# A change to a kernel

A Trainium2 kernel in raw Bass. Each change is traced through the code before it is run; then its result is given, and at the end why.

## The inputs

From the reference program:

~~~python
D_MODEL = 2048
BATCH = 1
SEQ = 256
DEPTH = 1
CONV_DIM = D_MODEL
CONV_WIDTH = 3
GDN_K_HEADS = 16
GDN_V_HEADS = 32
GDN_K_DIM = D_MODEL // GDN_K_HEADS
GDN_V_DIM = D_MODEL // GDN_V_HEADS
GDN_QK_WIDTH = GDN_K_HEADS * GDN_K_DIM
GDN_V_WIDTH = GDN_V_HEADS * GDN_V_DIM
GDN_CONV_WIDTH = 4
GDN_CHUNK = 64
FOX_HEADS = 16
FOX_DIM = D_MODEL // FOX_HEADS
FOX_WIDTH = FOX_HEADS * FOX_DIM
Q_BLOCK = 128
D_FF = 4 * D_MODEL
LN_EPS = 1e-5
NORM_EPS = 1e-6
DEEPNORM_ALPHA = (2 * DEPTH) ** 0.25
DEEPNORM_BETA = (8 * DEPTH) ** -0.25
SPLIT_SIZES = (CONV_DIM, CONV_DIM, CONV_DIM,
               GDN_QK_WIDTH, GDN_QK_WIDTH, GDN_V_WIDTH, GDN_V_WIDTH,
               GDN_V_HEADS, GDN_V_HEADS,
               FOX_WIDTH, FOX_WIDTH, FOX_WIDTH, FOX_HEADS,
               D_MODEL, D_MODEL, D_MODEL)
IN_WIDTH = sum(SPLIT_SIZES)
kernel_name = 'hybrid_conv_gdn_fox_gated_merge_deepnorm_adaln'
~~~

The reference program's inputs, by name, type and shape:

~~~text
x: float32 [1, 256, 2048]
c: float32 [1, 2048]
w_ada: float32 [1, 2048, 12288]
b_ada: float32 [1, 12288]
w_in: float32 [1, 2048, 26704]
conv_w: float32 [1, 3, 2048]
gdn_conv_w: float32 [1, 4, 6144]
gdn_a_log: float32 [1, 32]
gdn_dt_bias: float32 [1, 32]
gdn_norm_w: float32 [1, 64]
fox_f_bias: float32 [1, 16]
w_branch_a: float32 [1, 2048, 2048]
w_branch_b: float32 [1, 2048, 2048]
w_branch_c: float32 [1, 2048, 2048]
w_o: float32 [1, 2048, 2048]
ln1_g: float32 [1, 2048]
ln1_b: float32 [1, 2048]
w_ff1: float32 [1, 2048, 8192]
w_ff2: float32 [1, 8192, 2048]
ln2_g: float32 [1, 2048]
ln2_b: float32 [1, 2048]
~~~

## The kernel

This version passes the check below. Parts that the changes do not touch are left out, as marked.

~~~python
import concourse.bass as bass
from concourse import mybir
from contextlib import ExitStack
import math
F32 = mybir.dt.float32
F32R = mybir.dt.float32r
ALU = mybir.AluOpType
ACT = mybir.ActivationFunctionType
P = 128
S = 256
MT = S // P
D = 2048
KT = D // P
NC = 512
NCH = D // NC
BPC = NC // P
UK = 2
UPJ = KT // UK
RAWS = 4
PARTS = 4
FENCES = 4
LEAD = 3
DFF = 4 * D
VH = 32
DV = D // VH
CH = 64
NCK = S // CH
FH = 16
KPC = BPC
VPC = NC // DV
PAIRS = KPC // 2
LEVELS = 5
TAPS_A, TAPS_G = 3, 4
LN_EPS, NORM_EPS = 1e-5, 1e-6
LOG_TERMS = 8
ALPHA = 2.0 ** 0.25
BIG = 1e30
NMOD = 6 * NCH
NMOD_FIRST = 2 * NCH
OFF_CB, OFF_CC, OFF_CH = 0, D, 2 * D
OFF_GQ, OFF_GK, OFF_GV, OFF_GZ = 3 * D, 4 * D, 5 * D, 6 * D
OFF_BA = 7 * D
OFF_FQ = 7 * D + 2 * VH
OFF_FK, OFF_FV, OFF_F = OFF_FQ + D, OFF_FQ + 2 * D, OFF_FQ + 3 * D
OFF_MA = OFF_F + FH
NSM = 2 * VH + FH
MAIN_JOBS = (OFF_GQ, OFF_GK, OFF_GV, OFF_GZ, OFF_FQ, OFF_FK, OFF_FV, OFF_CC, OFF_CH, OFF_CB)
J_GQ, J_GK, J_GV, J_GZ, J_FQ, J_FK, J_FV, J_CC, J_CH, J_CB = range(10)
MAIN_UNITS = len(MAIN_JOBS) * UPJ
MODS = (NMOD - NMOD_FIRST) // NCH
MAIN_RAW = MAIN_UNITS + MODS * UPJ
MOD_AFTER = (*range(3, 11), 15, 16, 24, 25, *range(35, 43), *range(49, 61))
R_MAIN = NMOD_FIRST * UPJ
R_MERGE = R_MAIN + NCH * MAIN_RAW
R_OUT = R_MERGE + 3 * NCH * 2 * UPJ
R_FF = R_OUT + NCH * UPJ
J_MERGE = NCH * len(MAIN_JOBS)
J_OUT = J_MERGE + 3 * NCH * 2
J_FF = J_OUT + NCH
FFQ = DFF // D
FF_JOBS = 2 * NCH
MOD_BANK = (0, 0, 3, 3)
def mod_after(u):
    return MOD_AFTER.index(u) if u in MOD_AFTER else None
def raw_place(u):
    return u + sum(mod_after(v) is not None for v in range(min(u, MAIN_UNITS)))
def plain_place(u):
    return u
class Signal:
    def __init__(self, sem, per):
        self.sem, self.per, self.made = sem, per, 0
    def value(self, i, k):
        return i * self.per + k
class Order:
    def __init__(self, eng, sem):
        self.eng, self.sem, self.base, self.i, self.pad, self.n, self.last = eng, sem, 0, 0, 0, 0, None
    def begin(self, i, pad):
        self.i, self.pad, self.n, self.last = i, pad, 0, None
    def do(self, ins, sig=None, k=None):
        if sig is None:
            self.n += 1
            ins.then_inc(self.sem, 1)
            self.last = (self.sem, self.i * self.pad + (self.base + self.n))
        else:
            sig.made += 1
            ins.then_inc(sig.sem, 1)
            self.last = (sig.sem, sig.value(self.i, k))
    def do_count(self, ins, sem, value):
        ins.then_inc(sem, 1)
        self.last = (sem, value)
    def after(self):
        if self.last is not None:
            self.eng.wait_ge(self.last[0], self.last[1])
            self.last = None
    def end(self, passes=1):
        assert self.n <= self.pad, (self.n, self.pad)
        self.after()
        if self.n:
            self.eng.wait_ge(self.sem, self.i * self.pad + (self.base + self.n))
        if self.pad > self.n:
            self.eng.sem_inc(self.sem, self.pad - self.n)
        self.base += passes * self.pad
        self.i = 0
def layer_program(nc, x, c, w_ada, b_ada, w_in, conv_w, gdn_conv_w, gdn_a_log, gdn_dt_bias,
# ... lines 105 to 107 left out
    with ctx:
        base = (nc.sbuf_base + 31) // 32 * 32
        top = [0]
        def sb(name, shape, dt=F32, at=None):
            size = (4 * math.prod(shape[1:]) + 31) // 32 * 32
            if at is None:
                at = top[0]
                top[0] += size
            assert base + at + size <= nc.sbuf_usable_end, (name, at, size, nc.sbuf_usable_end)
            return nc.alloc_sbuf_tensor_at(name, shape, dt, offset=base + at)
        def flat(t):
            return t[:, :, :].rearrange("p a b -> p (a b)")
# ... lines 120 to 125 left out
        QC = sb("QC", [P, BPC, S])
        KC = sb("KC", [P, BPC, S])
        VC = sb("VC", [P, BPC, S])
        FV = VC[:, :, :].rearrange("p (m b) s -> p m (b s)", m=MT)
        SZ = sb("SZ", [P, MT, NC])
        ktok = sb("ktok", [P, MT, NC])
        vtok = sb("vtok", [P, MT, NC])
        FQ = sb("FQ", [P, BPC, S])
        FK = sb("FK", [P, BPC, S])
        at0 = top[0]
        X = [dict() for _ in range(2)]
        for e in range(2):
# ... lines 138 to 145 left out
            X[e]["O1"] = X[e]["V"][:, 0, :]
        y_at = top[0]
        yT = [sb(f"y_{b}_T", [P, KT, S]) for b in "abc"]
        ident = sb("ident", [P, P])
        ones = sb("ones", [P, P])
        upper = sb("upper", [P, P])
        chunk_upper = sb("chunk_upper", [P, P])
        level_mask = sb("level_mask", [P, LEVELS + 1, P])
        causal_big = sb("causal_big", [P, P])
        mod = sb("mod", [P, 6 * KT])
        bada = sb("bada", [P, 6 * KT])
        c_act = sb("c_act", [P, KT])
        lnc_at = top[0]
        top[0] += 4 * 2 * KT
        cwg = sb("cwg", [P, TAPS_G, 3 * KT])
        cwa = sb("cwa", [P, TAPS_A, KT])
# ... lines 162 to 165 left out
        cur = sb("cur", [P, 5, MT, VPC])
        cur_cd = sb("cur_cd", [P, NCK, VPC])
        cur_f = sb("cur_f", [P, MT, KPC])
        cur_cwg = sb("cur_cwg", [P, 3, TAPS_G, BPC])
        cur_cwa = sb("cur_cwa", [P, TAPS_A, BPC])
        eps_b = sb("eps_b", [P, 3])
        fmax = sb("fmax", [P, 2, MT * KPC])
        rms = sb("rms", [P, MT * VPC])
        macc = sb("macc", [P, 2, NC])
        stage = sb("stage", [P, MT, NC])
        chunk_ones = sb("chunk_ones", [P, P], at=top[0] - 4 * MT * NC)
        half_rows = sb("half_rows", [P, 2, P], at=top[0] - 4 * MT * NC + 4 * P)
        SC = sb("SC", [P, KPC, 3 * P], at=at0)
        BI = sb("BI", [P, KPC, 3 * P], at=at0 + 4 * KPC * 3 * P)
        PT = sb("PT", [P, KPC, 3 * P], at=at0 + 8 * KPC * 3 * P)
        osq = [X[1]["T"], X[1]["TT"]]
        norm_tmp = [flat(X[e][n]) for n in ("B", "T") for e in range(2)]
        x_sb = sb("x_sb", [P, MT, D], at=y_at)
        uT = sb("uT", [P, KT, S], at=y_at + 16384)
# ... lines 185 to 188 left out
        lnc = sb("lnc", [P, 2, KT], at=lnc_at)
        log_s = sb("log_s", [P, MT, NSM], at=tmp_at)
        log_s2 = sb("log_s2", [P, MT, NSM], at=tmp_at + 4 * MT * NSM)
        gpar = sb("gpar", [P, 2 * VH + FH], at=y_at + 41984)
        z_hi = sb("z_hi", [P, KT, S], F32R, at=tmp_at)
        z_lo = sb("z_lo", [P, KT, S], F32R, at=tmp_at + 16384)
        merged = sb("merged", [P, MT, D], at=tmp_at + 32768)
        sig = sb("sig", [P, MT, NC], at=tmp_at + 49152)
        gated = sb("gated", [P, MT, NC], at=tmp_at + 53248)
        x1 = sb("x1", [P, MT, D], at=y_at)
        xr = sb("xr", [P, MT, D], at=y_at + 16384)
        gate_b = sb("gate_b", [P, D], at=y_at + 32768)
        ln_g = sb("ln_g", [P, D], at=y_at + 40960)
        ln_b = sb("ln_b", [P, D], at=tmp_at + 49152)
        gate2_b = sb("gate2_b", [P, D], at=tmp_at + 32768)
        ff_part = sb("ff_part", [P, MT, NC], at=tmp_at + 32768 + 8192)
        stats = sb("stats", [P, MT, NCH, 6], at=tmp_at + 57344)
        aggr = sb("aggr", [P, MT, 2], at=tmp_at + 57344 + 256)
        rstd = sb("rstd", [P, MT], at=tmp_at + 57344 + 288)
        acc = [ctx.enter_context(nc.psum_tensor(f"acc{p}", [P, MT, NC], F32)) for p in range(2)]
        bank = [ctx.enter_context(nc.psum_tensor(f"bank{p}", [P, NC], F32)) for p in range(4)]
        def signal(name, per=1):
            return Signal(ctx.enter_context(nc.semaphore(name)), per)
        raw_ready = [signal(f"raw_ready{s}") for s in range(RAWS)]
        raw_free, hi_ready, lo_ready, units_used = (
            signal(n) for n in ("raw_free", "hi_ready", "lo_ready", "units_used"))
        acc_free = [signal(f"acc_free{p}") for p in range(2)]
        own = {n: ctx.enter_context(nc.semaphore(f"{n}_order")) for n in ("act", "dve", "pool")}
        met = {n: signal(f"{n}_met") for n in ("pe", "act", "dve", "pool")}
        c_in, x_in, p_in, g_in, ws_in, ln_in, stored, slots_granted = (
            signal(n) for n in ("c_in", "x_in", "p_in", "g_in", "ws_in", "ln_in", "stored", "slots_granted"))
        N = {}
        for name, per in dict(
                ident_made=1, masks_made=1, c_turned_in=1, c_made=1, x_turned=1, x_copied=1, rows_turned=1, rows_in=1,
                macc_first=1, mcol_first=1, mod_first=1, u_even=1, u_odd=1,
                u_hi_made=1, u_lo_made=1, small_done=1, small_in=1, small_neg=1, small_exp=1, small_sp=1, logs_made=1,
                sums_done=1, sums_in=1, decay_left=1, ln_var=1, ln_rstd=1, out_made=1,
                macc_ready=MODS, mcol_done=MODS, mod_made=MODS,
                turned=3, cur_made=1, tap_made=3, conv_made=3, silu_made=3, sq_made=1, ssq_done=1, rn_made=1, qk_made=1,
                tok_done=2, k_tok_in=1, v_tok_in=1,
                kk_done=4, gb_done=4, d_made=4, decay_made=4, low_made=4, it_made=4, it_masked=4,
                low_turned=4, l_made=4, b_made=4 * (LEVELS + 1), t1_made=4, t1_turned=4, tt1_made=4,
                v_done=4 * LEVELS, v_made=4 * LEVELS, d_done=4 * LEVELS,
                tt_made=4 * LEVELS, t_made=4 * (LEVELS - 1), kb_made=4, vb_made=4,
                wt_done=4, wt_made=4, u_done=4, uu_made=4,
                ws_done=4 * NCK, qs_done=4 * NCK, vs_made=4 * NCK, o1_made=4 * NCK,
                in_done=4 * NCK, su_done=4 * NCK, s_made=4 * NCK, s_zero=4, o_made=4 * NCK,
                osq_made=MT, rms_in=1, rms_out=1, rms_used=1, yb_tok=MT, yb_turned=1, yb_made=1,
                f_turned=2, f_made=2, cum_done=1, bias_made=1, scores_done=1, fmax_made=1,
                scored=1, fexp_made=1, finv_made=1, prob_made=1, prob_turned=1, probT_made=1, yc_done=1, yc_made=1,
                c_turned=3, cc_made=1, ch_made=1, conv3_made=1, ya_made=1,
                y_hi=1, y_lo=1, z_turned=1, z_hi_made=1, z_lo_made=1, gate_done=1, gate_made=1,
                merged_made=1, ln_scaled=1, xhat_made=1, xhat_turned=1, u2_even=1, u2_odd=1, u2_hi=1, u2_lo=1,
                base_made=1, squared=NCH, h_turned=NCH, h_hi=NCH, h_lo=UPJ).items():
            N[name] = signal(name, per)
        fences = {n: signal(f"{n}_fence", FENCES) for n in ("pe", "act", "dve", "pool")}
        block = ctx.enter_context(nc.Block())
        w_in_t = w_in[0].rearrange("(k p) n -> p k n", p=P)
        w_ada_t = w_ada[0].rearrange("(k p) n -> p k n", p=P)
        w_br_t = [w[0].rearrange("(k p) n -> p k n", p=P) for w in (w_branch_a, w_branch_b, w_branch_c)]
        w_o_t = w_o[0].rearrange("(k p) n -> p k n", p=P)
        w_ff1_t = w_ff1[0].rearrange("(k p) n -> p k n", p=P)
        w_ff2_t = w_ff2[0].rearrange("(k p) n -> p k n", p=P)
        def meet(eng, me, n, order=None):
            if order is not None:
                order.after()
            eng.sem_inc(met[me].sem, 1)
            for other in met:
                if other != me:
                    eng.wait_ge(met[other].sem, n)
        def fence(eng, me, i, n, order=None, meanwhile=None):
            if order is not None:
                order.after()
            eng.sem_inc(fences[me].sem, 1)
            if meanwhile is not None:
                meanwhile()
            for other in fences:
                if other != me:
                    eng.wait_ge(fences[other].sem, fences[other].value(i, n))
        def halves_of(t, l, which):
            return t[:, :, :].rearrange("p q (b h c) -> p q b h c", h=2, c=2 << l)[:, :, :, which, :]
        def d_halves(e, which, l):
            packed = bank[2 + e][:, which * 4 * CH:(which + 1) * 4 * CH]
            return packed.rearrange("p (q b c) -> p q b c", q=4, c=2 << l)
        def d_half(e, which, q, l):
            return d_halves(e, which, l)[:, q]
        def u2(g, which):
            t = stage[:, g % 2, :]
            return t.rearrange("p (a b) -> p a b", a=2) if which == 2 else t[:, which * S:(which + 1) * S]
        def job_wait(eng, j):
            eng.wait_ge(units_used.sem, j * UPJ + (PARTS + UPJ))
        @block.sync
        def _(sp):
            def load(r, rl, src, k0, col):
                if not isinstance(col, int):
                    col = sp.snap(col)
                if not isinstance(k0, int):
                    k0 = sp.snap(k0)
                sp.wait_ge(raw_free.sem, r + 1)
                sp.sem_inc(slots_granted.sem, 1)
                sp.dma_start(raw[:, rl % RAWS, :, :], src[:, bass.ds(k0, UK), bass.ds(col, NC)]
                             ).then_inc(raw_ready[rl % RAWS].sem, 16)
# ... lines 291 to 321 left out
            for m in range(MT):
                sp.wait_ge(N["out_made"].sem, m + 1)
                sp.dma_start(out[0, m * P:(m + 1) * P, :], x1[:, m, :]).then_inc(stored.sem, 16)
            sp.wait_ge(stored.sem, 16 * MT)
        @block.gpsimd
        def _(pool):
# ... lines 328 to 342 left out
            def keep(t, pattern, start, cm, fill=0.0, op=ALU.is_ge):
                o.do(g.affine_select(out=t, in_=t, compare_op=op, fill=fill, base=start, pattern=pattern,
                                     channel_multiplier=cm))
                o.after()
# ... lines 347 to 366 left out
                def wait(name, k):
                    pool.wait_ge(N[name].sem, N[name].value(i, k))
# ... lines 369 to 374 left out
                        def scale_by(n, width):
                            return cur[:, n, :, 2 * k:2 * k + 2].unsqueeze(3).broadcast_to([P, MT, 2, width])
# ... lines 377 to 435 left out
        def _(act):
            o = Order(act, own["act"])
            a = nc.scalar
            def activate(dst, src, func, name=None, k=None, **kw):
                o.do(a.activation(dst, src, func, **kw), N[name] if name else None, k)
            def hi_unit(n, u, r, rl):
                act.wait_ge(raw_ready[rl % RAWS].sem, r)
                act.wait_ge(units_used.sem, n + 1)
                a.activation(w_hi[:, u % PARTS, :, :], raw[:, rl % RAWS, :, :], ACT.Copy).then_inc(hi_ready.sem, 1)
            def slots(i, units, unit0, raws, raw0, place, count):
                def one():
                    s = count[0]
                    count[0] += 1
                    if s % 2 and s // 2 < units:
                        u = s // 2 + LEAD
                        rl = place(u)
                        hi_unit(i * units + (unit0 + u), u, i * (16 * raws // RAWS) + 16 * ((raw0 + rl) // RAWS + 1), rl)
                def go_on(times=1):
                    for _ in range(times):
                        one()
                return go_on
            act.dma_start(rows[0:KT, 4, :], c[0].rearrange("(r p) -> r p", p=P)).then_inc(c_in.sem, 16)
            act.dma_start(x_sb[:, :, :], x[0].rearrange("(m p) n -> p m n", p=P)).then_inc(x_in.sem, 16)
            act.dma_start(rows[0:6 * KT, 0, :], b_ada[0].rearrange("(r p) -> r p", p=P)).then_inc(p_in.sem, 16)
            for n, src in enumerate((ln1_g, ln1_b)):
                act.dma_start(rows[KT * (n + 1):KT * (n + 2), 4, :], src[0].rearrange("(r p) -> r p", p=P)).then_inc(p_in.sem, 16)
            taps_rows = gdn_conv_w[0].rearrange("w (r p) -> (w r) p", p=P)
            for h in range(2):
                act.dma_start(rows[0:96, 1 + h, :], taps_rows[96 * h:96 * h + 96, :]).then_inc(p_in.sem, 16)
            act.dma_start(rows[0:TAPS_A * KT, 3, :], conv_w[0].rearrange("w (r p) -> (w r) p", p=P)).then_inc(p_in.sem, 16)
            for at, n, src in ((0, VH, gdn_a_log), (VH, VH, gdn_dt_bias), (2 * VH, FH, fox_f_bias)):
                act.dma_start(gpar[:, at:at + n], src[0].partition_broadcast(P)).then_inc(g_in.sem, 16)
            act.dma_start(norm_w[:, :], gdn_norm_w[0].partition_broadcast(P)).then_inc(g_in.sem, 16)
            act.dma_start(ws[:, :, 0:2 * VH], w_in_t[:, :, OFF_BA:OFF_BA + 2 * VH]).then_inc(ws_in.sem, 16)
            act.dma_start(ws[:, :, 2 * VH:NSM], w_in_t[:, :, OFF_F:OFF_F + FH]).then_inc(ws_in.sem, 16)
            o.begin(0, 60)
            act.wait_ge(N["c_turned_in"].sem, 1)
# ... lines 473 to 484 left out
            def make_hi(g):
                act.wait_ge(N["u_odd"].sem, g + 1)
                act.wait_ge(N["u_even"].sem, g + 1)
                activate(u_hi[:, 2 * g:2 * g + 2, :], uT[:, 2 * g:2 * g + 2, :], ACT.Copy, "u_hi_made", g + 1)
# ... lines 489 to 495 left out
            for u in range(LEAD):
                hi_unit(u, u, 16 * ((R_MAIN + u) // RAWS + 1), u)
            act.wait_ge(g_in.sem, 16 * 4)
            activate(gpar[:, 0:VH], gpar[:, 0:VH], ACT.Exp)
            act.wait_ge(N["small_done"].sem, 1)
# ... lines 501 to 515 left out
            with act.Fori(0, NCH) as i:
# ... lines 517 to 519 left out
                def wait(name, k):
                    act.wait_ge(N[name].sem, N[name].value(i, k))
                def until(job):
                    while count[0] < (job + 1) * KT:
                        next_slot()
                def take_job(job, dst, func=ACT.Copy):
                    until(job)
                    job_wait(act, i * len(MAIN_JOBS) + job)
                    o.do_count(a.activation(dst, acc[job % 2][:, :, :], func),
                               acc_free[job % 2].sem, i * (len(MAIN_JOBS) // 2) + (job // 2 + 2))
# ... lines 530 to 650 left out
                for h in range(2):
                    activate(yT[1][:, bass.ds(i * BPC + 2 * h, 2), :],
                             bank[h][:, :].rearrange("p (a b) -> p a b", a=2), ACT.Copy,
                             *(("yb_made", 1) if h else ()))
                wait("finv_made", 1)
                for f in range(KPC):
                    for t in range(MT):
                        s_ = SC[:, f, t * P:(1 + 2 * t) * P]
                        activate(s_, s_, ACT.Copy, *(("prob_made", 1) if (f, t) == (KPC - 1, MT - 1) else ()),
                                 scale=fmax[:, 1, MT * f + t:MT * f + t + 1])
                next_slot(2)
                next_slot()
                wait("prob_turned", 1)
                for f in range(KPC):
                    activate(PT[:, f, :], bank[f][:, 0:3 * P], ACT.Copy, *(("probT_made", 1) if f == KPC - 1 else ()))
                next_slot(4)
                for n, job in ((1, J_CH), (2, J_CB)):
                    wait("c_turned", n)
                    if n == 1:
                        for h in range(2):
                            activate(FQ[:, 2 * h:2 * h + 2, :].rearrange("p a b -> p (a b)"), bank[h][:, :], ACT.Copy,
                                     *(("cc_made", 1) if h else ()))
                    take_job(job, stage[:, :, :])
                    next_slot(2)
                assert count[0] >= 2 * MAIN_UNITS
                o.end(NCH)
            meet(act, "act", 1, o)
            def hi_split(dst, src, name, first):
                for n in range(4):
                    activate(dst[:, 4 * n:4 * n + 4, :], src[:, 4 * n:4 * n + 4, :], ACT.Copy, name, first + n)
            for b in range(3):
                o.begin(0, 10)
                if b:
                    job_wait(act, J_MERGE + 2 * NCH * b - 1)
                hi_split(z_hi, yT[b], "y_hi", 4 * b + 1)
                o.end()
                with act.Fori(0, NCH) as i:
                    o.begin(i, 10)
                    count = [0]
                    next_slot = slots(i, 2 * UPJ, J_MERGE * UPJ + b * 2 * UPJ * NCH, 2 * UPJ,
                                      R_MERGE + b * 2 * UPJ * NCH, plain_place, count)
                    for _ in range(KT + 1):
# ... lines 693 to 695 left out
                    act.wait_ge(acc_free[1].sem, i + (j // 2 + 1))
                    o.do_count(a.activation(sig[:, :, :], acc[0][:, :, :], ACT.Sigmoid),
                               acc_free[0].sem, i + (j // 2 + 2))
                    while count[0] < 4 * UPJ:
                        next_slot()
                    o.end(NCH)
            act.wait_ge(N["y_lo"].sem, 3 * 4)
            act.dma_start(x1[:, :, :], x[0].rearrange("(m p) n -> p m n", p=P)).then_inc(ln_in.sem, 16)
            act.dma_start(ln_g[:, :], ln1_g[0].partition_broadcast(P)).then_inc(ln_in.sem, 16)
            o.begin(0, 40)
            for n in range(8):
                act.wait_ge(N["z_turned"].sem, n + 1)
                activate(z_hi[:, 2 * n:2 * n + 2, :], bank[n % 4][:, :].rearrange("p (a b) -> p a b", a=2), ACT.Copy, "z_hi_made", n + 1)
            act.wait_ge(N["merged_made"].sem, 3 * NCH)
            act.dma_start(ln_b[:, :], ln1_b[0].partition_broadcast(P)).then_inc(ln_in.sem, 16)
            def gate_rows(which, dst):
                for n in range(NCH):
                    act.wait_ge(N["gate_done"].sem, which * NCH + n + 1)
                    activate(dst[:, n * NC:(n + 1) * NC], bank[n][:, :], ACT.Copy, "gate_made", which * NCH + n + 1)
            gate_rows(0, gate_b)
            o.end()
            with act.Fori(0, NCH // 2) as i:
                count = [0]
                next_slot = slots(i, 2 * UPJ, J_OUT * UPJ, 2 * UPJ, R_OUT, plain_place, count)
                while count[0] < 4 * UPJ:
                    next_slot()
            def ln_scale(which):
                act.wait_ge(N["ln_var"].sem, (which + 1) * MT)
                activate(rstd[:, :], aggr[:, :, 1], ACT.Ln, bias=eps_b[:, 2:3])
                o.after()
                activate(rstd[:, :], rstd[:, :], ACT.Exp, "ln_rstd", which + 1, scale=-0.5)
            o.begin(0, 60)
            gate_rows(1, gate2_b)
            ln_scale(0)
            def make_hi(g):
                act.wait_ge(N["u2_even"].sem, g + 1)
                act.wait_ge(N["u2_odd"].sem, g + 1)
                activate(u_hi[:, 2 * g:2 * g + 2, :], u2(g, 2), ACT.Copy, "u2_hi", g + 1)
            for g in range(KT // 2):
                k = 2 * g
                act.wait_ge(N["xhat_turned"].sem, k + 1)
                if g >= 2:
# ... lines 738 to 745 left out
            with act.Fori(0, FFQ) as i:
# ... lines 747 to 749 left out
                for j in range(NCH):
# ... lines 751 to 761 left out
                    for h in range(2):
                        activate(z_hi[:, 4 * j + 2 * h:4 * j + 2 * h + 2, :],
                                 bank[2 * (j % 2) + h][:, :].rearrange("p (a b) -> p a b", a=2), ACT.Copy,
                                 *(("h_hi", j + 1) if h else ()))
                while count[0] < FF_JOBS * KT:
                    next_slot()
                o.end(FFQ)
            act.wait_ge(N["base_made"].sem, 1)
            act.dma_start(ln_g[:, :], ln2_g[0].partition_broadcast(P)).then_inc(ln_in.sem, 16)
            act.dma_start(ln_b[:, :], ln2_b[0].partition_broadcast(P)).then_inc(ln_in.sem, 16)
            o.begin(0, 20)
            ln_scale(1)
            o.end()
        @block.vector
        def _(dve):
            o = Order(dve, own["dve"])
            v = nc.vector
            def tt(dst, in0, in1, op, name=None, k=None):
                o.do(v.tensor_tensor(dst, in0, in1, op), N[name] if name else None, k)
            def ts(dst, in0, s1, s2, op0, op1=ALU.bypass, name=None, k=None):
                o.do(v.tensor_scalar(dst, in0, s1, s2, op0, op1), N[name] if name else None, k)
            def stt(dst, in0, scalar, in1, op0, op1, name=None, k=None):
                o.do(v.scalar_tensor_tensor(dst, in0, scalar, in1, op0, op1), N[name] if name else None, k)
            def copy(dst, src, name=None, k=None):
                o.do(v.tensor_copy(dst, src), N[name] if name else None, k)
            def lo_unit(n, u, rl):
                dve.wait_ge(hi_ready.sem, n + 1)
                dve.wait_ge(units_used.sem, n + 1)
                v.tensor_tensor(w_lo[:, u % PARTS, :, :], raw[:, rl % RAWS, :, :], w_hi[:, u % PARTS, :, :],
                                ALU.subtract).then_inc(lo_ready.sem, 1)
                dve.wait_ge(lo_ready.sem, n + 1)
                dve.sem_inc(raw_free.sem, 1)
            def mod_unit(m, r, rl, into):
                dve.wait_ge(raw_ready[rl % RAWS].sem, r)
                for q in range(UK):
                    k = UK * m + q
                    src = raw[:, rl % RAWS, q, :]
                    o.after()
                    if k == 0:
                        ts(into, src, c_act[:, 0:1], None, ALU.mult)
                    else:
                        stt(into, src, c_act[:, k:k + 1], into, ALU.mult, ALU.add)
                o.after()
                dve.sem_inc(raw_free.sem, 1)
            def slots(i, units, unit0, raws, raw0, place, count):
                def one():
                    s = count[0]
                    count[0] += 1
                    if s % 2 and s // 2 < units:
                        u = s // 2 + LEAD
                        rl = place(u)
                        lo_unit(i * units + (unit0 + u), u, rl)
                        m = mod_after(u) if place is raw_place and u < MAIN_UNITS else None
                        if m is not None:
                            n = m // UPJ
                            if m % UPJ == 0 and n >= 2:
                                dve.wait_ge(N["mcol_done"].sem, N["mcol_done"].value(i, n - 1))
                            rl += 1
                            mod_unit(m % UPJ, i * (16 * raws // RAWS) + 16 * ((raw0 + rl) // RAWS + 1), rl, macc[:, n % 2, :])
                            if m % UPJ == UPJ - 1:
                                dve.sem_inc(N["macc_ready"].sem, 1)
                def go_on(times=1):
                    for _ in range(times):
                        one()
                return go_on
# ... lines 827 to 845 left out
            def make_lo(g):
                dve.wait_ge(N["u_hi_made"].sem, g + 1)
                tt(u_lo[:, 2 * g:2 * g + 2, :], uT[:, 2 * g:2 * g + 2, :], u_hi[:, 2 * g:2 * g + 2, :], ALU.subtract, "u_lo_made", g + 1)
# ... lines 849 to 857 left out
            dve.wait_ge(N["small_in"].sem, 1)
            dve.wait_ge(g_in.sem, 16 * 4)
            def both(t):
                return t.unsqueeze(1).broadcast_to([P, MT, t.shape[1]])
# ... lines 862 to 901 left out
                def wait(name, k):
                    dve.wait_ge(N[name].sem, N[name].value(i, k))
                def until(job):
                    while count[0] < (job + 1) * KT:
                        next_slot()
                def taps(dst, srcs, w, ntap, sig_name, sig_k, between=0, first=0):
                    for n in range(first, ntap):
                        o.after()
                        for b in range(BPC):
                            tap = ntap - 1 - n
                            last = n == ntap - 1 and b == BPC - 1
                            args = (sig_name, sig_k) if last else (None, None)
                            if n == 0:
                                ts(dst[:, b, :], srcs(b), w(b, tap), None, ALU.mult, name=args[0], k=args[1])
                            else:
                                stt(dst[:, b, n:S], srcs(b)[:, 0:S - n], w(b, tap), dst[:, b, n:S], ALU.mult, ALU.add, *args)
                        next_slot(between)
                def mod_columns(n):
                    wait("mcol_done", n + 1)
                    at = i * (MODS * BPC) + (NMOD_FIRST + n) * BPC
                    tt(mod[:, bass.ds(at, BPC)], bank[MOD_BANK[n]][:, 0:BPC], bada[:, bass.ds(at, BPC)], ALU.add, "mod_made", n + 1)
                def halves(n):
                    return lambda b: bank[n + b // 2][:, (b % 2) * S:(b % 2 + 1) * S]
# ... lines 925 to 962 left out
                        def over_heads(lo):
                            a = bank[e][:, lo:lo + MT * P].rearrange("p (t c) -> p t c", t=MT)
                            return a.unsqueeze(2).broadcast_to([P, MT, 2, P])
# ... lines 966 to 1100 left out
            o.after()
            tt(lnc[:, :, :], lnc[:, :, :], scale2.unsqueeze(1).broadcast_to([P, 2, KT]), ALU.mult)
            o.after()
            tt(lnc[:, 1, :], lnc[:, 1, :], mod[:, 3 * KT:4 * KT], ALU.add)
            o.end()
            meet(dve, "dve", 1, o)
            for b in range(3):
                for n in range(4):
                    dve.wait_ge(N["y_hi"].sem, 4 * b + n + 1)
                    tt(z_lo[:, 4 * n:4 * n + 4, :], yT[b][:, 4 * n:4 * n + 4, :], z_hi[:, 4 * n:4 * n + 4, :], ALU.subtract, "y_lo", 4 * b + n + 1)
                with dve.Fori(0, NCH) as i:
                    o.begin(i, 4)
# ... lines 1113 to 1130 left out
            for n in range(8):
                dve.wait_ge(N["z_hi_made"].sem, n + 1)
                tt(z_lo[:, 2 * n:2 * n + 2, :].rearrange("p a b -> p (a b)"), bank[n % 4][:, :],
                   z_hi[:, 2 * n:2 * n + 2, :].rearrange("p a b -> p (a b)"), ALU.subtract, "z_lo_made", n + 1)
            dve.wait_ge(ln_in.sem, 16 * 3)
            o.begin(0, 4)
            ts(ln_g[:, :], ln_g[:, :], ALPHA, None, ALU.mult)
            ts(ln_b[:, :], ln_b[:, :], ALPHA, None, ALU.mult, name="ln_scaled", k=1)
            o.end()
            dve.wait_ge(N["gate_made"].sem, NCH)
            with dve.Fori(0, NCH // 2) as i:
                o.begin(i, 8)
                count = [0]
                next_slot = slots(i, 2 * UPJ, J_OUT * UPJ, 2 * UPJ, R_OUT, plain_place, count)
                for j in range(2):
                    while count[0] < (j + 1) * KT:
                        next_slot()
                    job_wait(dve, i * 2 + (J_OUT + j))
                    cols = bass.ds(i * (2 * NC) + j * NC, NC)
                    gb = gate_b[:, cols].unsqueeze(1).broadcast_to([P, MT, NC])
                    o.do_count(v.tensor_tensor(xr[:, :, cols], acc[j][:, :, :], gb, ALU.mult), acc_free[j].sem, i + (J_OUT // 2 + 2))
                    o.after()
# ... lines 1153 to 1158 left out
            o.begin(0, 60)
            def ln_statistics(which):
                for m in range(MT):
                    o.do(v.bn_aggr(aggr[:, m, :], stats[:, m, :, :].rearrange("p a b -> p (a b)")), N["ln_var"], which * MT + m + 1)
                dve.wait_ge(N["ln_rstd"].sem, which + 1)
            ln_statistics(0)
            for n in range(NCH):
# ... lines 1166 to 1168 left out
            def make_lo(g):
                dve.wait_ge(N["u2_hi"].sem, g + 1)
                tt(u_lo[:, 2 * g:2 * g + 2, :], u2(g, 2), u_hi[:, 2 * g:2 * g + 2, :], ALU.subtract, "u2_lo", g + 1)
# ... lines 1172 to 1211 left out
            ln_statistics(1)
            dve.wait_ge(ln_in.sem, 16 * 5)
            for m in range(MT):
                stt(xr[:, m, :], xr[:, m, :], aggr[:, m, 0:1], ln_g[:, :], ALU.subtract, ALU.mult)
# ... lines 1216 to 1219 left out
        def _(pe):
            t_ = nc.tensor
            def mm(dst, lhsT, rhs, start=True, stop=True):
                return t_.matmul(dst, lhsT, rhs, start=start, stop=stop)
            def turn(dst, src):
                return t_.transpose(dst, src, ident[:, :])
            def k_tile(n, u, q, dst, j, left):
# ... lines 1227 to 1240 left out
            def slots(i, units, unit0, count, left):
                def one():
                    s = count[0]
                    count[0] += 1
                    if s < 2 * units:
                        job = s // KT
                        k_tile(i * units + (unit0 + s // 2), s // 2, s % 2, job % 2,
                               i * (units // UPJ // 2) + (unit0 // UPJ + job) // 2 + 1, left(job, s))
                def go_on(times=1):
                    for _ in range(times):
                        one()
                return go_on
# ... lines 1253 to 1255 left out
            pe.sem_inc(N["mcol_first"].sem, 2)
            pe.wait_ge(c_in.sem, 16)
            pe.wait_ge(N["ident_made"].sem, 1)
            t_.transpose(bank[1][:, 0:KT], rows[0:KT, 4, :], ident[0:KT, 0:KT]).then_inc(N["c_turned_in"].sem, 1)
            pe.wait_ge(x_in.sem, 16)
            for n in range(8):
                if n >= 2:
# ... lines 1263 to 1267 left out
                last.then_inc(N["x_turned"].sem, 1)
            pe.wait_ge(p_in.sem, 16 * 6)
            for n, (at, r) in enumerate(((0, 96), (96, 96), (192, 96), (288, 48), (336, 3 * KT))):
                last = t_.transpose(bank[0][:, at:at + r], rows[0:r, n, :], ident[0:r, 0:r])
# ... lines 1272 to 1274 left out
            for n in range(NMOD_FIRST):
# ... lines 1276 to 1279 left out
                last.then_inc(N["mcol_first"].sem, 1)
            pe.wait_ge(ws_in.sem, 32)
            pe.wait_ge(N["x_copied"].sem, 8)
            for k in range(KT):
# ... lines 1284 to 1297 left out
            with pe.Fori(0, NCH) as i:
                count = [0]
                next_slot = slots(i, MAIN_UNITS, 0, count, lambda job, s: (u_hi, u_lo))
                def wait(name, k):
                    pe.wait_ge(N[name].sem, N[name].value(i, k))
                def until(job):
                    while count[0] < (job + 1) * KT:
                        next_slot()
                def wait_taken(job):
                    pe.wait_ge(acc_free[job % 2].sem, i * (len(MAIN_JOBS) // 2) + (job // 2 + 2))
                def turn_stage(b0, name, k):
                    for b in range(BPC):
                        for m in range(MT):
                            last = turn(bank[b0 + b // 2][:, (b % 2) * S + m * P:(b % 2) * S + (m + 1) * P],
                                        stage[:, m, b * P:(b + 1) * P])
                    last.then_inc(N[name].sem, 1)
                def mod_columns(n):
                    wait("macc_ready", n + 1)
                    for b in range(BPC):
                        last = mm(bank[MOD_BANK[n]][:, b:b + 1], macc[:, n % 2, b * P:(b + 1) * P], ones[:, 0:1])
                    last.then_inc(N["mcol_done"].sem, 1)
# ... lines 1319 to 1350 left out
                def delta_pair(pair):
                    wait("mod_made", pair + 1)
                    fence(pe, "pe", i, 2 + pair, None, next_slot)
                    for e in range(2):
# ... lines 1355 to 1489 left out
                wait("prob_made", 1)
                wait("mod_made", 3)
                for f in range(KPC):
                    for n in range(3):
                        last = turn(bank[f][:, n * P:(n + 1) * P], SC[:, f, n * P:(n + 1) * P])
                last.then_inc(N["prob_turned"].sem, 1)
                next_slot(2)
# ... lines 1497 to 1508 left out
                for n, job in ((1, J_CH), (2, J_CB)):
# ... lines 1510 to 1514 left out
                    else:
                        wait("mod_made", 4)
                    turn_stage(2 * (n % 2), "c_turned", n + 1)
                    next_slot()
                assert count[0] >= 2 * MAIN_UNITS
            pe.sem_inc(met["pe"].sem, 1)
            for b in range(3):
                with pe.Fori(0, NCH) as i:
                    count = [0]
                    def merge_left(job, s):
                        if job == 0:
                            return u_hi, u_lo
                        if s % 4 == 0:
                            pe.wait_ge(N["y_lo"].sem, 4 * b + (s - KT) // 4 + 1)
                        return z_hi, z_lo
                    next_slot = slots(i, 2 * UPJ, J_MERGE * UPJ + b * 2 * UPJ * NCH, count, merge_left)
                    for _ in range(4 * UPJ):
                        next_slot()
            for n in range(8):
                pe.wait_ge(N["merged_made"].sem, 2 * NCH + n // 2 + 1)
                if n >= 4:
                    pe.wait_ge(N["z_lo_made"].sem, n - 3)
                for q in range(2):
                    k = 2 * n + q
                    for m in range(MT):
                        last = turn(bank[n % 4][:, q * S + m * P:q * S + (m + 1) * P], merged[:, m, k * P:(k + 1) * P])
                last.then_inc(N["z_turned"].sem, 1)
            def gate_rows(which, at):
                for n in range(NCH):
                    if which:
                        pe.wait_ge(N["gate_made"].sem, NCH)
                    for b in range(BPC):
                        k = at + n * BPC + b
                        last = mm(bank[n][:, b * P:(b + 1) * P], mod[:, k:k + 1].broadcast_to([P, P]), ident[:, :])
                    last.then_inc(N["gate_done"].sem, 1)
            pe.wait_ge(N["z_lo_made"].sem, 8)
            gate_rows(0, 2 * KT)
            with pe.Fori(0, NCH // 2) as i:
                count = [0]
                next_slot = slots(i, 2 * UPJ, J_OUT * UPJ, count, lambda job, s: (z_hi, z_lo))
                for _ in range(4 * UPJ):
                    next_slot()
            gate_rows(1, 5 * KT)
            pe.wait_ge(N["gate_made"].sem, 2 * NCH)
            for k in range(KT):
                pe.wait_ge(N["xhat_made"].sem, k // BPC + 1)
                if k >= 4:
                    pe.wait_ge(N["u2_odd" if k % 2 else "u2_even"].sem, k // 2 - 1)
                for m in range(MT):
                    last = turn(bank[k % 4][:, m * P:(m + 1) * P], x1[:, m, k * P:(k + 1) * P])
                last.then_inc(N["xhat_turned"].sem, 1)
            with pe.Fori(0, FFQ) as i:
                count = [0]
                def ff_left(job, s):
                    if job == 0 and s % 2 == 0:
                        pe.wait_ge(N["u2_lo"].sem, s // 2 + 1)
                    if job < NCH:
                        return u_hi, u_lo
                    if job == NCH and s % 2 == 0:
                        pe.wait_ge(N["h_lo"].sem, N["h_lo"].value(i, (s - NCH * KT) // 2 + 1))
                    return z_hi, z_lo
                next_slot = slots(i, FF_JOBS * UPJ, J_FF * UPJ, count, ff_left)
                for j in range(FF_JOBS):
                    while count[0] < (j + 1) * KT:
                        next_slot()
                    if j < NCH:
                        next_slot(2)
                        pe.wait_ge(N["squared"].sem, N["squared"].value(i, j + 1))
                        for b in range(BPC):
                            for m in range(MT):
                                last = turn(bank[2 * (j % 2) + b // 2][:, (b % 2) * S + m * P:(b % 2) * S + (m + 1) * P],
                                            stage[:, m, b * P:(b + 1) * P])
                        last.then_inc(N["h_turned"].sem, 1)
_INPUTS = ["x", "c", "w_ada", "b_ada", "w_in", "conv_w", "gdn_conv_w", "gdn_a_log", "gdn_dt_bias",
           "gdn_norm_w", "fox_f_bias", "w_branch_a", "w_branch_b", "w_branch_c", "w_o", "ln1_g", "ln1_b",
           "w_ff1", "w_ff2", "ln2_g", "ln2_b"]
def kernel(**inputs):
    import numpy as np
    import concourse.bacc as bacc
    from concourse.bass_utils import run_bass_kernel_spmd
    nc = bacc.Bacc("TRN2", target_bir_lowering=False, num_devices=1)
    arrays, args = {}, []
    for name in _INPUTS:
        arrays[f"in_{name}"] = np.ascontiguousarray(inputs[name])
        args.append(nc.dram_tensor(f"in_{name}", arrays[f"in_{name}"].shape, F32, kind="ExternalInput").ap())
    out = nc.dram_tensor("out_dram", (1, S, D), F32, kind="ExternalOutput").ap()
    layer_program(nc, *args, out)
    return run_bass_kernel_spmd(nc, [arrays], core_ids=[0]).results[0]["out_dram"]
~~~

## The check

Each version is built for the chip and then run in the instruction-level simulator with its race detector on. The run must end, and the outputs must be finite and agree with the reference within bounds. A version can fail by a data race, a semaphore race, a deadlock, NaN or inf, wrong values, a read of memory that it has not written, or a refusal by the build. The simulator fills memory that was never written with NaN and refuses most reads of bytes that still belong to an earlier tile.

## Change 1, to the kernel above

~~~diff
--- before.py
+++ after.py
@@ -205,6 +205,7 @@
         stats = sb("stats", [P, MT, NCH, 6], at=tmp_at + 57344)
         aggr = sb("aggr", [P, MT, 2], at=tmp_at + 57344 + 256)
         rstd = sb("rstd", [P, MT], at=tmp_at + 57344 + 288)
+        gate_d = nc.dram_tensor("gate_d", (2, D), F32)
         acc = [ctx.enter_context(nc.psum_tensor(f"acc{p}", [P, MT, NC], F32)) for p in range(2)]
         bank = [ctx.enter_context(nc.psum_tensor(f"bank{p}", [P, NC], F32)) for p in range(4)]
         def signal(name, per=1):
@@ -215,8 +216,9 @@
         acc_free = [signal(f"acc_free{p}") for p in range(2)]
         own = {n: ctx.enter_context(nc.semaphore(f"{n}_order")) for n in ("act", "dve", "pool")}
         met = {n: signal(f"{n}_met") for n in ("pe", "act", "dve", "pool")}
-        c_in, x_in, p_in, g_in, ws_in, ln_in, stored, slots_granted = (
-            signal(n) for n in ("c_in", "x_in", "p_in", "g_in", "ws_in", "ln_in", "stored", "slots_granted"))
+        c_in, x_in, p_in, g_in, ws_in, ln_in, stored, slots_granted, gate_out, gate_in = (
+            signal(n) for n in ("c_in", "x_in", "p_in", "g_in", "ws_in", "ln_in", "stored", "slots_granted",
+                                "gate_out", "gate_in"))
         N = {}
         for name, per in dict(
                 ident_made=1, masks_made=1, c_turned_in=1, c_made=1, x_turned=1, x_copied=1, rows_turned=1, rows_in=1,
@@ -237,7 +239,7 @@
                 f_turned=2, f_made=2, cum_done=1, bias_made=1, scores_done=1, fmax_made=1,
                 scored=1, fexp_made=1, finv_made=1, prob_made=1, prob_turned=1, probT_made=1, yc_done=1, yc_made=1,
                 c_turned=3, cc_made=1, ch_made=1, conv3_made=1, ya_made=1,
-                y_hi=1, y_lo=1, z_turned=1, z_hi_made=1, z_lo_made=1, gate_done=1, gate_made=1,
+                y_hi=1, y_lo=1, z_turned=1, z_hi_made=1, z_lo_made=1,
                 merged_made=1, ln_scaled=1, xhat_made=1, xhat_turned=1, u2_even=1, u2_odd=1, u2_hi=1, u2_lo=1,
                 base_made=1, squared=NCH, h_turned=NCH, h_hi=NCH, h_lo=UPJ).items():
             N[name] = signal(name, per)
@@ -675,6 +677,9 @@
                 assert count[0] >= 2 * MAIN_UNITS
                 o.end(NCH)
             meet(act, "act", 1, o)
+            act.wait_ge(N["mod_made"].sem, MODS * NCH)
+            for n, at in enumerate((2 * KT, 5 * KT)):
+                act.dma_start(gate_d[n].rearrange("(k p) -> p k", p=P), mod[:, at:at + KT]).then_inc(gate_out.sem, 16)
             def hi_split(dst, src, name, first):
                 for n in range(4):
                     activate(dst[:, 4 * n:4 * n + 4, :], src[:, 4 * n:4 * n + 4, :], ACT.Copy, name, first + n)
@@ -702,17 +707,15 @@
             act.wait_ge(N["y_lo"].sem, 3 * 4)
             act.dma_start(x1[:, :, :], x[0].rearrange("(m p) n -> p m n", p=P)).then_inc(ln_in.sem, 16)
             act.dma_start(ln_g[:, :], ln1_g[0].partition_broadcast(P)).then_inc(ln_in.sem, 16)
+            act.wait_ge(gate_out.sem, 32)
+            act.dma_start(gate_b[:, :], gate_d[0].partition_broadcast(P)).then_inc(gate_in.sem, 16)
             o.begin(0, 40)
             for n in range(8):
                 act.wait_ge(N["z_turned"].sem, n + 1)
                 activate(z_hi[:, 2 * n:2 * n + 2, :], bank[n % 4][:, :].rearrange("p (a b) -> p a b", a=2), ACT.Copy, "z_hi_made", n + 1)
             act.wait_ge(N["merged_made"].sem, 3 * NCH)
             act.dma_start(ln_b[:, :], ln1_b[0].partition_broadcast(P)).then_inc(ln_in.sem, 16)
-            def gate_rows(which, dst):
-                for n in range(NCH):
-                    act.wait_ge(N["gate_done"].sem, which * NCH + n + 1)
-                    activate(dst[:, n * NC:(n + 1) * NC], bank[n][:, :], ACT.Copy, "gate_made", which * NCH + n + 1)
-            gate_rows(0, gate_b)
+            act.dma_start(gate2_b[:, :], gate_d[1].partition_broadcast(P)).then_inc(gate_in.sem, 16)
             o.end()
             with act.Fori(0, NCH // 2) as i:
                 count = [0]
@@ -725,7 +728,6 @@
                 o.after()
                 activate(rstd[:, :], rstd[:, :], ACT.Exp, "ln_rstd", which + 1, scale=-0.5)
             o.begin(0, 60)
-            gate_rows(1, gate2_b)
             ln_scale(0)
             def make_hi(g):
                 act.wait_ge(N["u2_even"].sem, g + 1)
@@ -1137,7 +1139,7 @@
             ts(ln_g[:, :], ln_g[:, :], ALPHA, None, ALU.mult)
             ts(ln_b[:, :], ln_b[:, :], ALPHA, None, ALU.mult, name="ln_scaled", k=1)
             o.end()
-            dve.wait_ge(N["gate_made"].sem, NCH)
+            dve.wait_ge(gate_in.sem, 32)
             with dve.Fori(0, NCH // 2) as i:
                 o.begin(i, 8)
                 count = [0]
@@ -1539,23 +1541,12 @@
                     for m in range(MT):
                         last = turn(bank[n % 4][:, q * S + m * P:q * S + (m + 1) * P], merged[:, m, k * P:(k + 1) * P])
                 last.then_inc(N["z_turned"].sem, 1)
-            def gate_rows(which, at):
-                for n in range(NCH):
-                    if which:
-                        pe.wait_ge(N["gate_made"].sem, NCH)
-                    for b in range(BPC):
-                        k = at + n * BPC + b
-                        last = mm(bank[n][:, b * P:(b + 1) * P], mod[:, k:k + 1].broadcast_to([P, P]), ident[:, :])
-                    last.then_inc(N["gate_done"].sem, 1)
             pe.wait_ge(N["z_lo_made"].sem, 8)
-            gate_rows(0, 2 * KT)
             with pe.Fori(0, NCH // 2) as i:
                 count = [0]
                 next_slot = slots(i, 2 * UPJ, J_OUT * UPJ, count, lambda job, s: (z_hi, z_lo))
                 for _ in range(4 * UPJ):
                     next_slot()
-            gate_rows(1, 5 * KT)
-            pe.wait_ge(N["gate_made"].sem, 2 * NCH)
             for k in range(KT):
                 pe.wait_ge(N["xhat_made"].sem, k // BPC + 1)
                 if k >= 4:
~~~

### Trace

1. Hunks in order.
   - `gate_d`: a new DRAM tensor (2, D), F32.
   - Semaphores: `gate_out` and `gate_in` are added, and `gate_done` and `gate_made` leave the table.
   - ACT after `meet`: waits `mod_made` 16, then two DMAs copy `mod[:, 32:48]` and `mod[:, 80:96]` to `gate_d[0]` and `gate_d[1]`.
   - ACT after `y_lo` 12: waits `gate_out` 32, then loads `gate_b`. After `merged_made` 12 it loads `gate2_b`. Both `gate_rows` calls go.
   - DVE: the `gate_made` wait becomes `gate_in` 32.
   - PE: both `gate_rows` calls (banks 0 to 3) go, with `pe.wait_ge(N["gate_made"].sem, 2 * NCH)`.

2. Operand forms. `gate_d[n]` is a 1-D view of 2048 elements. `rearrange("(k p) -> p k", p=P)` gives [128, 16] with steps 1 and 128, and `mod[:, at:at + KT]` is [128, 16]. The shapes match, SBUF partitions come from dim 0, and both sides are F32, so an ACT-issued DMA needs no cast. The last DRAM dim is strided. The Trainium skill's DMA page says such a pattern lowers to one descriptor per element, a cost rather than an error: 2048 elements over 16 engines is 128 each plus one, far below 65,535. Whether the builder wants an explicit permission for it is not shown. The destination names each element once. `gate_d[n].partition_broadcast(P)` has the form of `ln1_g[0].partition_broadcast(P)`, with a 1-D DRAM row as source and [128, 2048] as destination. `dram_tensor` without `kind` relies on a default that the printed lines do not show.

3. Are the values the same? The old matmul had `lhsT = mod[:, k:k + 1].broadcast_to([P, P])` and `rhs = ident`, so out[m, j] = sum over p of mod[p, k]·ident[p, j] = mod[j, k], placed at column (k - at)·128 + j. The new path writes mod[p, at + k] to DRAM element k·128 + p, then copies the row to all partitions. Element 0 is mod[0, 32]; element 1000 = 7·128 + 104 is mod[104, 39]; element 2047 is mod[127, 47]. The second row starts at 5·16 = 80. Both layouts agree.

4. Is `mod` finished when it is read? DVE writes `at = i * (MODS * BPC) + (NMOD_FIRST + n) * BPC` = 16i + 32 + 4n. Trip 0 fills 32..47; trip 1 fills 48..63; trip 3 fills 80..95. Each write increments `mod_made` once: 4 per trip, 16 after four, and ACT waits for `MODS * NCH` = 16. `meet(act, "act", 1, o)` also waits for DVE's meeting, which stands after the `lnc` operations and `o.end()`. The printed late read of `mod` in that tail, `mod[:, 3 * KT:4 * KT]`, is not a gate slice. No printed line writes `mod` after the meeting. Closed for the printed lines.

5. DRAM read after write. DMAs on one queue are not ordered by that queue when the later one reads what the earlier one writes. Both stores increment `gate_out` by 16, and ACT waits 32 before the first load. 32 needs every increment of both stores, so no partial mix can meet it. The `gate2_b` load comes later on the same issuing sequencer. Closed by `act.wait_ge(gate_out.sem, 32)`.

6. `gate_b` lies at y_at+32768..40960. Each `yT` is 16·256·4 = 16384 bytes, so this is the first half of `yT[2]`. It used to be filled after all the merge work; now it is filled right after `y_lo` 12. Could a `yT[2]` read still be pending? ACT reads `yT[2]` in `hi_split` with `y_hi` values 9..12, and `o.end()` waits for the last. DVE reads it for `z_lo` with `y_lo` 9..12, and ACT waits 12. Merge matmuls read `z_hi`/`z_lo` or `u_hi`/`u_lo`, not `yT`. `x1` ends at y_at+16384, `xr` spans 16384..32768, and `ln_g` starts at 40960. Disjoint, so this closes on `act.wait_ge(N["y_lo"].sem, 3 * 4)`.

7. `gate2_b` lies at tmp_at+32768..40960, and `merged` is [128, 2, 2048] at tmp_at+32768..49152. The load therefore lands on `merged[:, 0, :]`, at a much earlier time than before. Does PE still read it? PE transposes `merged` for n = 0..7. At n = 0 it waits `merged_made` 9 and increments `z_turned` to 1; at n = 4 it waits 11 and `z_lo_made` 1; at n = 7 it waits 11 and increments `z_turned` to 8. The increment is attached to the last transpose, and PE completes matmuls in program order. ACT's loop waits `z_turned` 1 through 8 before it reaches the new DMA, so all 32 transposes are complete. The last writes of `merged` are covered by `merged_made` 12. Closed.

8. Does anything use those bytes between that load and the last FF use? `z_hi` and `z_lo` end at tmp_at+32768; `ff_part` starts at 40960, exactly where `gate2_b` ends; `ln_b` starts at 49152; `stats` is at 57344. The output phase prints `acc`, `gate_b` and `xr`. Part of the DVE output loop and the FF tail are left out, so their use of this range is not visible. No printed access falls there.

9. Reader waits. DVE waits `gate_in` 32, the total of both loads, before the output loop. `gate_b` is read there and `gate2_b` can only be read later on the same engine. Neither partial count meets 32. This replaces both the NCH wait and the later ordering through ACT's `ln_rstd`. Other readers of the gates are not printed.

10. Deadlock? ACT needs `gate_out` from its own earlier DMAs, `z_turned` from PE and `merged_made` from DVE. PE at n = 7 needs `z_lo_made` 4, given by DVE after `z_hi_made` 4 from ACT. DVE reaches `gate_in` only after producing `z_lo_made` 8 and after `ln_in` 48. `ln_b` and `gate2_b` depend on neither of those DVE waits. There is no cycle.

11. Removed PE blocks and their waits. Before the output jobs PE keeps `pe.wait_ge(N["z_lo_made"].sem, 8)`. With `gate_rows(1)` gone, the next bank writes are the `x1` transposes, where k = 0 writes `bank[0]`. Its previous readers were ACT at n = 4 and DVE at n = 4; `z_lo_made` 8 covers DVE, and DVE waited `z_hi_made` for each n, so ACT is covered too. k = 3 on `bank[3]` is covered the same way by n = 7. The transposes also wait for `xhat_made`. For k ≥ 4 the `u2` waits are unchanged. No bank conflict appears.

12. ACT bookkeeping. After the z loop, `o.last` is `z_hi_made` 8; `o.end()` waits for it and pads 40. In the next span `ln_scale(0)` waits `ln_var` 2, then orders its two activations with `o.after()`. The removed activations carried named signals, so own-semaphore counts do not shift. The semaphore total is unchanged: two out, two in. Every printed use of `gate_made` and `gate_done` is removed; a use in left-out text would be a missing key, and none is printed.

13. Weighing: the riskiest new access is the `gate2_b` load over `merged`, closed by ACT's wait for `z_turned` 8. The `gate_b` load over `yT[2]` closes on `y_lo` 12, and the DRAM round trip on the full counts of 32. What remains is the builder's treatment of the element-strided store and the default kind, plus left-out users of the moved ranges. The forecast is that the version passes.

Verdict before the run: it passes the check (chance of passing: 83 in 100).

### Result

The version was refused by the build.

~~~text
ValueError: Your last dimension for gate_d ap.ap=[[1, 128], [128, 16]] isn't contiguous! This results in O(n) DMAs for 1 element each. Fix or silence with `dma_start(..., allow_slow_non_contiguous=True)` or `with nc.allow_non_contiguous_dma(reason=...)`, which add [1, 1] padding
  line 1592, in kernel: layer_program(nc, *args, out)
  line 437, in layer_program: @block.scalar
  line 682, in _: act.dma_start(gate_d[n].rearrange("(k p) -> p k", p=P), mod[:, at:at + KT]).then_inc(gate_out.sem, 16)
~~~

## Trying a fix

The build refuses the store at line 682. Step 2 saw its strided last dimension but took it for a mere cost and left the builder's view open. In the message, `[1, 128], [128, 16]` is `gate_d[n].rearrange("(k p) -> p k", p=P)`: 128 partitions one element apart, then 16 elements 128 apart. Change 1 added this line, and its loop makes both stores alike. This repair is to supply contiguous runs in DRAM and still deliver column k·128 + p to the readers. Storing in p·16 + k order gives runs of 16, but a reordering load would be strided again. So whole rows go to the two halves of `xr`, unused until the output loop, and VectorE reorders them on chip, where strides are allowed.

~~~diff
--- before.py
+++ after.py
@@ -680,5 +680,5 @@
             act.wait_ge(N["mod_made"].sem, MODS * NCH)
             for n, at in enumerate((2 * KT, 5 * KT)):
-                act.dma_start(gate_d[n].rearrange("(k p) -> p k", p=P), mod[:, at:at + KT]).then_inc(gate_out.sem, 16)
+                act.dma_start(gate_d[n].rearrange("(p k) -> p k", k=KT), mod[:, at:at + KT]).then_inc(gate_out.sem, 16)
             def hi_split(dst, src, name, first):
                 for n in range(4):
@@ -709,5 +709,5 @@
             act.dma_start(ln_g[:, :], ln1_g[0].partition_broadcast(P)).then_inc(ln_in.sem, 16)
             act.wait_ge(gate_out.sem, 32)
-            act.dma_start(gate_b[:, :], gate_d[0].partition_broadcast(P)).then_inc(gate_in.sem, 16)
+            act.dma_start(xr[:, 0, :], gate_d[0].partition_broadcast(P)).then_inc(gate_in.sem, 16)
             o.begin(0, 40)
             for n in range(8):
@@ -716,5 +716,5 @@
             act.wait_ge(N["merged_made"].sem, 3 * NCH)
             act.dma_start(ln_b[:, :], ln1_b[0].partition_broadcast(P)).then_inc(ln_in.sem, 16)
-            act.dma_start(gate2_b[:, :], gate_d[1].partition_broadcast(P)).then_inc(gate_in.sem, 16)
+            act.dma_start(xr[:, 1, :], gate_d[1].partition_broadcast(P)).then_inc(gate_in.sem, 16)
             o.end()
             with act.Fori(0, NCH // 2) as i:
@@ -1141,4 +1141,8 @@
             o.end()
             dve.wait_ge(gate_in.sem, 32)
+            o.begin(0, 2)
+            for n, dst in enumerate((gate_b, gate2_b)):
+                copy(dst[:, :].rearrange("q (k p) -> q k p", p=P), xr[:, n, :].rearrange("q (p k) -> q k p", k=KT))
+            o.end()
             with dve.Fori(0, NCH // 2) as i:
                 o.begin(i, 8)
~~~

Every DRAM side now ends in a contiguous run. `xr` covers `yT[1]`, whose reads end before `y_lo` 12. The copies into `gate_b` and `gate2_b` follow `y_hi` 12 and `z_hi_made` 8, hence the last reads of `yT[2]` and `merged`; `o.end()` completes them before `xr` is rewritten. The two increments fill the pad of 2. The remaining risk is a left-out user of the `xr` or `gate2_b` bytes, or a second fault hidden by the refusal; passing is likely. Chance of passing: 86 in 100.

The patched version passed the check.

The pass confirms the layout cure; the patched version was not run on a chip. The patch cures the fault for the check and keeps the DRAM round trip. Contiguous runs in DRAM were not the only possible repair: the message also offers `allow_slow_non_contiguous=True` or `nc.allow_non_contiguous_dma`, which was not tried. It gives up direct loads into `gate_b` and `gate2_b`, adding two VectorE copies before the output loop. That `xr` is unused until then, and that no left-out line uses the bytes of `gate2_b` between its copy and its readers, are guesses at left-out lines. For the first gate, `gb` could perhaps read the p·16 + k order by strides instead; no run tested that.

## Why change 1 failed

The deciding rule comes from the message: in a raw Bass kernel the builder refuses a DMA whose last dimension is not contiguous unless the call or its context permits it. The Trainium skill's page "DMA: Bandwidth & Descriptors" gives the cost, one descriptor per element, and advises making that dimension contiguous. Before the change the gates had no DRAM side: PE's matmuls against `ident` and ACT's copies out of PSUM made the rows.

On a chip. The build refuses this version, so no program exists and nothing reaches a chip.

The trace in hindsight. Step 2 called the strided store "a cost rather than an error", which is false for this builder. It tested the descriptor count only against 65,535, a limit on each engine's queue that says nothing of the builder's contiguity check. Step 13 named the store as a remaining risk but still forecast a pass. The printed rearrange, with no permission on the call, was enough to expose the refusal to someone who knows the builder's contiguity check.

Step 7 also has a wrong count. At n = 7 the PE wait is `2 * NCH + n // 2 + 1` = 8 + 3 + 1 = 12, not 11. Its conclusion stands for the version traced: ACT still waits for `z_turned` 8 and `merged_made` 12 before the `gate2_b` load. In the patched version that load goes to `xr[:, 1, :]`, and VectorE writes `gate2_b` only after `z_hi_made` 8.

To carry over. When a change to a raw Bass kernel adds a DMA, write out the steps and counts of its DRAM side, whether a rearrange or a slice made them: if the last dimension steps more than 1, like the 128 here, expect this builder to refuse it unless the call or its context permits it. Staying under the descriptor limit does not answer that question.
